# A change to a kernel

A Trainium2 kernel in raw Bass. Each change is traced through the code before it is run; then its result is given, and at the end why.

## The inputs

From the reference program:

~~~python
D_MODEL = 1024
BATCH = 1
SEQ = 1024
DEPTH = 2
HEAD_DIM = 64
RET_HEADS = 8
NSA_HEADS = 8
NSA_KV_GROUPS = 2
NSA_GROUP_SIZE = NSA_HEADS // NSA_KV_GROUPS
RET_W = RET_HEADS * HEAD_DIM
NSA_W = NSA_HEADS * HEAD_DIM
NSA_KV_W = NSA_KV_GROUPS * HEAD_DIM
N_BRANCHES = 3
EVEN_IN_W = 4 * RET_W + NSA_W + 2 * N_BRANCHES * NSA_KV_W + NSA_HEADS * N_BRANCHES
RET_CHUNK = 128
CMP_STRIDE = 16
CMP_BLOCK = 2 * CMP_STRIDE
CMP_HIDDEN = 128
SEL_BLOCK = 64
TOP_N = 8
WINDOW = 256
NSA_QBLOCK = 64
CONV_WIDTH = 3
N_GROUPS = 4
EXPERTS_PER_GROUP = 8
N_EXPERTS = N_GROUPS * EXPERTS_PER_GROUP
TOP_K_IN_GROUP = 2
D_EXPERT = 256
MOE_ROW_BLOCK = 256
N_EVEN = (DEPTH + 1) // 2
N_ODD = DEPTH // 2
RMS_EPS = 1e-6
NEG_INF = -1e30
F32 = jnp.float32
kernel_name = "hybrid_retention_nsa_shortconv_hmoe"
_drawn_inputs = setup_inputs
def setup_inputs(seed: int = 0) -> dict:
    key = jax.random.key(seed)
    k = jax.random.split(key, 24)
    nrm = lambda kk, shape, sc: jax.random.normal(kk, shape, F32) * sc
    d = HEAD_DIM
    return {
        "x": nrm(k[0], (BATCH, SEQ, D_MODEL), 1.0),
        "mix_norm_g": 1.0 + nrm(k[1], (DEPTH, D_MODEL), 0.02),
        "ffn_norm_g": 1.0 + nrm(k[2], (DEPTH, D_MODEL), 0.02),
        "ev_w_in": nrm(k[3], (N_EVEN, D_MODEL, EVEN_IN_W), D_MODEL ** -0.5),
        "ev_cmp_pe": nrm(k[4], (N_EVEN, 2, CMP_BLOCK, d), 0.1),
        "ev_w_cmp1": nrm(k[5], (N_EVEN, 2, CMP_BLOCK * d, CMP_HIDDEN), (CMP_BLOCK * d) ** -0.5),
        "ev_w_cmp2": nrm(k[6], (N_EVEN, 2, CMP_HIDDEN, d), CMP_HIDDEN ** -0.5),
        "ev_q_norm_g": 1.0 + nrm(k[7], (N_EVEN, d), 0.02),
        "ev_k_norm_g": 1.0 + nrm(k[8], (N_EVEN, N_BRANCHES, d), 0.02),
        "ev_ret_norm_g": 1.0 + nrm(k[9], (N_EVEN, d), 0.02),
        "ev_w_out": nrm(k[10], (N_EVEN, RET_W + NSA_W, D_MODEL), (RET_W + NSA_W) ** -0.5),
        "od_w_in": nrm(k[11], (N_ODD, D_MODEL, 3 * D_MODEL), D_MODEL ** -0.5),
        "od_conv_w": nrm(k[12], (N_ODD, CONV_WIDTH, D_MODEL), CONV_WIDTH ** -0.5),
        "od_conv_b": nrm(k[13], (N_ODD, D_MODEL), 0.01),
        "od_w_out": nrm(k[14], (N_ODD, D_MODEL, D_MODEL), D_MODEL ** -0.5),
        "moe_wg_group": nrm(k[15], (DEPTH, D_MODEL, N_GROUPS), D_MODEL ** -0.5),
        "moe_bg_group": nrm(k[16], (DEPTH, N_GROUPS), 0.01),
        "moe_wg_expert": nrm(k[17], (DEPTH, D_MODEL, N_EXPERTS), D_MODEL ** -0.5),
        "moe_bg_expert": nrm(k[18], (DEPTH, N_EXPERTS), 0.01),
        "moe_w_gate": nrm(k[19], (DEPTH, N_EXPERTS, D_MODEL, D_EXPERT), D_MODEL ** -0.5),
        "moe_w_up": nrm(k[20], (DEPTH, N_EXPERTS, D_MODEL, D_EXPERT), D_MODEL ** -0.5),
        "moe_w_down": nrm(k[21], (DEPTH, N_EXPERTS, D_EXPERT, D_MODEL), D_EXPERT ** -0.5),
    }
def setup_inputs(seed=0):
    import zlib
    import numpy as np
    out = dict(_drawn_inputs(seed))
    spreads = {}
    factors = {'ev_q_norm_g': 3.473, 'ev_k_norm_g': 3.525, 'od_conv_b': 3.837, 'moe_bg_group': 3.819}
    for name, (base, spread) in spreads.items():
        noise = np.random.default_rng([zlib.crc32(name.encode()), seed]).standard_normal(out[name].shape)
        drawn = base * np.exp(spread * noise) if base else spread * noise
        out[name] = __import__('jax').numpy.asarray(drawn.astype(out[name].dtype))
    for name, factor in factors.items():
        out[name] = (out[name] * factor).astype(out[name].dtype)
    return out
~~~

## The kernel

This version passes the check below. Parts that the changes do not touch are left out, as marked.

~~~python
import numpy as np
import concourse.bass as bass
from concourse import mybir
from contextlib import ExitStack
F32 = mybir.dt.float32
F32R = mybir.dt.float32r
BF16 = mybir.dt.bfloat16
I32 = mybir.dt.int32
ALU = mybir.AluOpType
ACT = mybir.ActivationFunctionType
X = mybir.AxisListType.X
ds = bass.ds
P = 128
S = 1024
D = 1024
NT = S // P
KT = D // P
HD = 64
RH = 8
NH = 8
G = 2
R = NH // G
RET_W = RH * HD
NSA_W = NH * HD
KV_W = G * HD
N_BRANCH = 3
# ... lines 27 to 32 left out
NC_ = S // CMP_STRIDE
# ... lines 34 to 42 left out
COLS = 512
class Pool_:
    ENOUGH = 80
    used_up = []
    def __init__(self, nc, name, whole=False, clear=True):
        self.nc, self.name, self.ctx, self.used, self.whole, self.clear = nc, name, ExitStack(), [], whole, clear
        if whole:
            Pool_.used_up = []
    def __enter__(self):
        return self
    def __exit__(self, *a):
        Pool_.used_up.extend(self.used)
        if (self.whole or self.clear and len(Pool_.used_up) > self.ENOUGH) and a[0] is None:
            self.nc.clear_and_free_semaphores(Pool_.used_up)
            self.nc.all_engine_barrier()
            Pool_.used_up = []
        return self.ctx.__exit__(*a)
    def sb(self, name, shape, dt=F32):
        return self.ctx.enter_context(self.nc.sbuf_tensor(f"{self.name}_{name}", shape, dt))
    def ps(self, name, shape, dt=F32):
        return self.ctx.enter_context(self.nc.psum_tensor(f"{self.name}_{name}", shape, dt))
    def sem(self, name):
        self.used.append(self.nc.alloc_semaphore(f"{self.name}_{name}"))
        return self.used[-1]
    def sems(self, name, n=2):
        return [self.sem(f"{name}{j}") for j in range(n)]
def row_of(vec, n=P):
    return bass.AP(tensor=vec.tensor, offset=vec.offset, ap=[[0, n]] + [list(x) for x in vec.ap])
# ... lines 71 to 77 stand in the diff
        ps_t = m.ps("ps_t", [P, U, KT, P])
        loaded, mixed, stored = m.sems("loaded", U), m.sems("mixed", U), m.sems("stored", U)
        summed, root_ready, normed = m.sems("summed", U), m.sems("root_ready", U), m.sems("normed", U)
        transposed, hi_ready, lo_ready = m.sems("transposed", U), m.sems("hi_ready", U), m.sems("lo_ready", U)
        gain_loaded = m.sem("gain_loaded")
        apart = m.sem("apart")
        if gain is not None:
            gains = m.sb("gains", [P, D])
            xn = m.sb("xn", [P, U, D])
# ... lines 87 to 91 left out
        if mix is not None:
            slots, gates, mix_out, region = mix
            ya = region.mix_rows(U)
            expert_rows = (ya, xn)
        rows = xn if gain is not None else xin
        with nc.Block() as block:
            @block.sync
            def _(sp):
                if gain is not None:
                    sp.dma_start(gains[:], row_of(gain)).then_inc(gain_loaded, 16)
                with sp.Fori(0, NT // U) as i:
                    for u in range(U):
                        first, second = sp.snap((U * i + u) * P), sp.snap((U * i + u) * P + S)
                        stores = sp.snap(i * 16) if mix is not None else None
                        sp.wait_ge(transposed[u], i)
                        if mix is not None:
                            sp.sem_inc(apart, 1)
                            sp.wait_ge(stored[u], stores)
                        sp.dma_start(xin[:, u, :], src[ds(first, P), :]).then_inc(loaded[u], 16)
                        if mix is not None:
                            for c, row in enumerate((first, second)):
                                sp.dma_start(expert_rows[c][:, u, :], slots[ds(row, P), :]
                                             ).then_inc(loaded[u], 16)
                    for u in range(U):
                        first = sp.snap((U * i + u) * P)
# ... lines 117 to 124 stand in the diff
            @block.scalar
            def _(act):
                if gain is not None:
                    act.wait_ge(eps_ready, 1)
                with act.Fori(0, NT // U) as i:
                    if gain is not None:
                        for u in range(U):
                            if mix is None:
                                act.wait_ge(loaded[u], 16 * i + 16)
                            else:
                                act.wait_ge(mixed[u], i + 1)
# ... lines 136 to 140 left out
                            act.activation(root[:, u:u + 1], ssq[:, u:u + 1], ACT.Sqrt, bias=eps[:],
                                           scale=1.0 / D).then_inc(root_ready[u], 1)
                    for u in range(U):
                        act.wait_ge(transposed[u], i + 1)
                        act.activation(xT_hi[:, :, ds((U * i + u) * P, P)], ps_t[:, u, :, :],
                                       ACT.Copy).then_inc(hi_ready[u], 1)
# ... lines 147 to 176 left out
            def _(pe):
                with pe.Fori(0, NT // U) as i:
                    for u in range(U):
                        pe.wait_ge(*((normed[u], i + 1) if gain is not None else (loaded[u], 16 * i + 16)))
                        pe.wait_ge(*((lo_ready[u], i) if xT_lo is not None else (hi_ready[u], i)))
# ... lines 182 to 184 left out
class Region:
    def __init__(self, m):
        self.all = m.sb("region", [P, 2 * KT * COLS])
# ... lines 188 to 191 left out
    def mixer_rows(self):
        gate, qkv, nq = NT * RET_W, 2 * 3 * RET_W, 2 * NSA_W
# ... lines 194 to 196 left out
    def mix_rows(self, n):
        return self.all[:, 0:n * D].rearrange("p (u n) -> p u n", u=n)
    def gate_up(self):
        return self.all[:, 0:2 * KT * DE].rearrange("p (j k n) -> p j k n", j=2, k=KT)
    def down(self):
        return self.all[:, 2 * KT * DE:2 * KT * DE + DE // P * D].rearrange("p (k n) -> p k n", k=DE // P)
    def rows(self):
        return self.all[:, 2 * KT * DE + DE // P * D:].rearrange("p (e n) -> p e n", e=2)
class FirstWeights:
# ... lines 206 to 216 stand in the diff
    wide = [min(COLS, width - b * COLS) for b in range(n_blocks)]
    HALF = KT // 2
    XS, BANKS = 3, 4
    with Pool_(nc, name) as m:
        raw = [region.block(b) for b in range(2)]
        xT_hi, xT_lo = m.sb("xT_hi", [P, KT, S], F32R), m.sb("xT_lo", [P, KT, S], F32R)
        w_hi = m.sb("w_hi", [P, 2, KT, COLS], F32R)
        w_lo = m.sb("w_lo", [P, 2, KT, COLS], F32R)
        xin = m.sb("xin", [P, XS, D])
        xn = m.sb("xn", [P, 2, D])
        gains = m.sb("gains", [P, D])
        stage = m.sb("stage", [P, 4, COLS])
        eps = m.sb("eps", [P, 1])
        ssq, root, rstd = (m.sb(n, [P, NT]) for n in ("ssq", "root", "rstd"))
        ps_t = m.ps("ps_t", [P, 2, KT, P])
        ps = m.ps("ps", [P, BANKS, COLS])
        gain_loaded, eps_ready = m.sem("gain_loaded"), m.sem("eps_ready")
        x_loaded, raw_loaded = m.sems("x_loaded", XS), m.sems("raw_loaded", 4)
        summed, rooted, normed, turned, x_high, x_low = (
            m.sem(n) for n in ("summed", "rooted", "normed", "turned", "x_high", "x_low"))
        hi_ready, lo_ready = m.sems("hi_ready"), m.sems("lo_ready")
        multiplied, staged = m.sem("multiplied"), m.sem("staged")
        stage_stored = m.sems("stage_stored", 4)
        w_k = w.rearrange("(k p) n -> p k n", p=P)
        with nc.Block() as block:
# ... lines 242 to 266 left out
            def _(act):
                def high(b, c):
                    at, n = slice(c * HALF, (c + 1) * HALF), wide[b]
                    act.wait_ge(raw_loaded[2 * (b % 2) + c], 16 * (b // 2 + 1))
                    if b >= 2:
                        act.wait_ge(multiplied, (b - 1) * NT)
                    act.activation(w_hi[:, b % 2, at, 0:n], raw[b % 2][:, at, 0:n], ACT.Copy).then_inc(hi_ready[b % 2], 1)
# ... lines 274 to 311 left out
            def _(dve):
                def low(b, c):
                    at, n = slice(c * HALF, (c + 1) * HALF), wide[b]
                    dve.wait_ge(hi_ready[b % 2], 2 * (b // 2) + c + 1)
                    dve.tensor_tensor(w_lo[:, b % 2, at, 0:n], raw[b % 2][:, at, 0:n],
                                      w_hi[:, b % 2, at, 0:n].bitcast(F32), ALU.subtract).then_inc(lo_ready[b % 2], 1)
# ... lines 318 to 396 left out
class ExpertData:
    def __init__(self, m, w_gate, w_up, w_down, region):
        self.first_rows = region.rows()
        self.gu, self.down, self.xg = [region.gate_up()], [region.down()], [self.first_rows[:, e, :] for e in range(2)]
        self.gu_loaded, self.down_loaded = m.sems("gu_loaded", EXPERT_BUFFERS), m.sems("down_loaded", EXPERT_BUFFERS)
        self.w_gate, self.w_up, self.w_down = w_gate, w_up, w_down
# ... lines 403 to 409 left out
    def load_gate_up(self, sp, e, buffer):
        for j, src in enumerate((self.w_gate, self.w_up)):
            sp.dma_start(self.gu[buffer][:, j, :, :],
                         src[ds(e, 1), :, :].rearrange("a (p k) n -> p (a k) n", k=KT)).then_inc(self.gu_loaded[buffer], 16)
# ... lines 414 to 417 left out
class Lists:
    def __init__(self, m, table, xn_dram):
        self.idx = m.sb("idx", [P, NE, 2], I32)
        self.loaded = m.sem("idx_loaded")
        self.gathered = m.sems("gathered", EXPERT_BUFFERS)
        self.table = table.rearrange("(s e) c -> s e c", e=NE)
        self.xn_dram = xn_dram
    def load(self, pool, w):
        pool.dma_start(self.idx[:], self.table[ds(w * P, P), :, :]).then_inc(self.loaded, 16)
        pool.wait_ge(self.loaded, w * 16 + 16)
    def gather(self, pool, e, rows, last_token):
        pool.indirect_dma_start(
# ... lines 430 to 443 stand in the diff
        xn = m.sb("xn", [P, 2, D])
        hT = m.sb("hT", [P, 2, KT, P])
        gains = m.sb("gains", [P, D])
# ... lines 447 to 463 left out
        most_f = m.sb("most_f", [P, 1])
        ps_o = m.ps("ps_o", [P, 2, D])
# ... lines 466 to 472 stand in the diff
            m.sem(n) for n in ("multiplied", "h_ready", "summed", "rooted", "normed"))
        turned, hT_ready, logits, logits_out = (m.sem(n) for n in ("turned", "hT_ready", "logits", "logits_out"))
        wr_ready = m.sem("wr_ready")
        picked, counted, counts_out, dest_ready = (m.sem(n) for n in ("picked", "counted", "counts_out", "dest_ready"))
# ... lines 477 to 489 stand in the diff
                        sp.wait_ge(normed, t - RS + 1)
                        sp.wait_ge(turned, t - RS + 1)
                    sp.dma_start(h[:, t % RS, :], residual[t * P:(t + 1) * P, :]).then_inc(res_loaded[t % RS], 16)
                for t in range(RS):
                    load_residual(t)
                sp.dma_start(gains[:], row_of(gain)).then_inc(consts_loaded, 16)
                sp.dma_start(wr[:, :, 0:NG], w_group.rearrange("(k p) n -> p k n", p=P)).then_inc(consts_loaded, 16)
                sp.dma_start(wr[:, :, NG:NL], w_expert.rearrange("(k p) n -> p k n", p=P)).then_inc(consts_loaded, 16)
                sp.dma_start(gains_T[:], gain.rearrange("(k p) -> p k", p=P), allow_slow_non_contiguous=True
                             ).then_inc(consts_loaded, 16)
                sp.dma_start(bias[:, 0:NG], row_of(b_group)).then_inc(consts_loaded, 16)
                sp.dma_start(bias[:, NG:NL], row_of(b_expert)).then_inc(consts_loaded, 16)
                sp.wait_ge(filled, 1)
                sp.dma_start(table.rearrange("(p r) c -> p (r c)", p=P), nowhere[:]).then_inc(cleared, 16)
                for t in range(NT):
                    sp.wait_ge(h_ready, 2 * t + 2)
                    sp.dma_start(stream_out[t * P:(t + 1) * P, :], h[:, t % RS, :]).then_inc(h_stored[t % RS], 16)
                    sp.wait_ge(normed, t + 1)
# ... lines 508 to 513 stand in the diff
                        data.load_down(sp, 0, 0)
                for s in range(RS):
                    sp.wait_ge(h_stored[s], 16 * len(range(s, NT, RS)))
# ... lines 517 to 519 left out
            def _(pool):
# ... lines 521 to 523 left out
                pool.tensor_copy(before_b[:], cst.before[:])
                pool.tensor_copy(ones_b[:], cst.ones[:]).then_inc(bf_ready, 1)
                last_token = pool.to_reg(S - 1)
                pool.wait_ge(w_low, 2 * CB)
# ... lines 528 to 543 left out
            def _(act):
                def high(p):
                    b, c = divmod(p, 2)
                    at = slice(c * HALF, (c + 1) * HALF)
                    act.wait_ge(raw_loaded[p], 16)
                    act.activation(w_hi[:, b, at, :], raw[b][:, at, :], ACT.Copy).then_inc(w_high, 1)
                def squares(t):
# ... lines 551 to 555 left out
                    act.activation(root[:, t:t + 1], ssq[:, t:t + 1], ACT.Sqrt, bias=eps[:], scale=1.0 / D).then_inc(rooted, 1)
                def take_turned(t):
                    act.wait_ge(turned, t + 1)
# ... lines 559 to 569 stand in the diff
                act.activation(e2, den, ACT.Exp).then_inc(exps, 1)
            @block.vector
            def _(dve):
                def low(p):
                    b, c = divmod(p, 2)
                    at = slice(c * HALF, (c + 1) * HALF)
                    dve.wait_ge(w_high, p + 1)
                    dve.tensor_tensor(w_lo[:, b, at, :], raw[b][:, at, :], w_hi[:, b, at, :].bitcast(F32), ALU.subtract
                                      ).then_inc(w_low, 1)
                def add_residual(t, b):
                    at = slice(b * COLS, (b + 1) * COLS)
                    dve.wait_ge(multiplied, 2 * t + b + 1)
                    if b == 0:
                        dve.wait_ge(res_loaded[t % RS], 16 * (t // RS + 1))
                    dve.tensor_tensor(h[:, t % RS, at], ps_o[:, t % 2, at], h[:, t % RS, at], ALU.add).then_inc(h_ready, 1)
# ... lines 585 to 627 left out
                def place(t):
                    dve.wait_ge(counted, t + 1)
                    dve.scalar_tensor_tensor(pos[:, t, :], ps_c[:, 0, 0:NE], float(NE), cst.iota[:, 0:NE], ALU.mult, ALU.add
                                             ).then_inc(counts_out, 1)
                    dve.drain()
                    for c in range(2):
                        dve.tensor_tensor(v32[:, t, :], chosen[:, c, t, :], pos[:, t, :], ALU.mult)
                        dve.drain()
# ... lines 636 to 648 stand in the diff
                    if t:
                        place(t - 1)
# ... lines 651 to 653 left out
                dve.tensor_tensor(t4[:], lg[:, :, 0:NG], top.unsqueeze(2).to_broadcast([P, NT, NG]), ALU.subtract)
                dve.tensor_tensor(den, second, best, ALU.subtract).then_inc(shifted, 1)
# ... lines 656 to 658 left out
                dve.tensor_copy(most[:], most_f[:])
# ... lines 660 to 664 left out
                dve.reciprocal(gates[:, 0:NT], least)
                dve.drain()
                dve.tensor_tensor(gates[:, NT:2 * NT], e2, gates[:, 0:NT], ALU.mult)
                dve.drain()
            @block.tensor
            def _(pe):
# ... lines 671 to 688 stand in the diff
                def router(t):
                    pe.wait_ge(hT_ready, t + 1)
# ... lines 691 to 695 left out
                def count(t):
                    pe.wait_ge(picked, t + 1)
                    pe.wait_ge(counts_out, t)
                    for j in range(t + 1):
# ... lines 700 to 711 stand in the diff
                    if t:
                        router(t - 1)
# ... lines 714 to 724 left out
def experts(nc, name, data, lists, slots, most, ident):
    U, B = 8, EXPERT_BUFFERS
    STEPS = NE // U
    with Pool_(nc, name) as m:
        gu_hi, gu_lo = (m.sb(n, [P, KT, 2 * DE], F32R) for n in ("gu_hi", "gu_lo"))
        d_hi, d_lo = (m.sb(n, [P, DE // P, D], F32R) for n in ("d_hi", "d_lo"))
        x_hi, x_lo = (m.sb(n, [P, 2, KT, P], F32R) for n in ("x_hi", "x_lo"))
# ... lines 732 to 737 left out
        ps_t = m.ps("ps_t", [P, 2, 2 * P])
        ps_y = m.ps("ps_y", [P, D])
        xg, w_gu, w_d, gu_loaded, down_loaded = data.xg, data.gu, data.down, data.gu_loaded, data.down_loaded
        HALF = KT // 2
# ... lines 742 to 746 left out
        zeroed, x_turned = m.sem("zeroed"), m.sems("x_turned", B)
# ... lines 748 to 752 left out
        h_turned, h_hi_ready, h_lo_ready, y_out = (m.sem(n) for n in ("h_turned", "h_hi_ready", "h_lo_ready", "y_out"))
# ... lines 754 to 777 left out
        with nc.Block() as block:
# ... lines 779 to 890 left out
            def _(act):
                def high(n, u, piece):
                    if piece == FIRST:
                        act.wait_ge(gu_loaded[u % B], 32 * uses(n, u) + 32)
                    if piece == DOWN:
                        act.wait_ge(down_loaded[u % B], 16 * uses(n, u) + 16)
                    act.wait_ge(piece_used[piece], n * U + u)
                    hi, _, raw = pieces[piece]
                    act.activation(hi, raw(u % B), ACT.Copy).then_inc(piece_hi[piece], 1)
# ... lines 900 to 937 left out
            def _(dve):
                def low(n, u, piece):
                    dve.wait_ge(piece_hi[piece], n * U + (u + 1))
                    hi, lo, raw = pieces[piece]
                    dve.tensor_tensor(lo, raw(u % B), hi.bitcast(F32), ALU.subtract).then_inc(piece_lo[piece], 1)
# ... lines 943 to 988 left out
def gated_conv(nc, name, xT_hi, xT_lo, w, conv_w, conv_b, zT_hi, zT_lo, ahead, region):
    PARTS = (1, 2, 0)
    with Pool_(nc, name) as m:
        raw = region.conv_weights()
        w_hi = m.sb("w_hi", [P, 3, KT, P], F32R)
        w_lo = m.sb("w_lo", [P, 3, KT, P], F32R)
# ... lines 995 to 1001 left out
        raw_loaded, hi_ready, lo_ready = m.sems("raw_loaded", 3), m.sems("hi_ready", 3), m.sems("lo_ready", 3)
        product, taps_loaded = m.sems("product", 3), m.sem("taps_loaded")
        apart = m.sem("apart")
        c_out, u_ready, z_ready, z_hi, z_lo = (m.sem(n) for n in ("c_out", "u_ready", "z_ready", "z_hi", "z_lo"))
        w_k = w.rearrange("(k p) n -> p k n", p=P)
        with nc.Block() as block:
            @block.sync
            def _(sp):
# ... lines 1010 to 1014 left out
                with sp.Fori(0, KT) as i:
                    for j in range(3):
                        col = sp.snap(i * P + PARTS[j] * D)
# ... lines 1018 to 1024 stand in the diff
                    act.wait_ge(raw_loaded[j], 16 * i + 16)
                    act.wait_ge(product[j], i)
                    act.activation(w_hi[:, j, :, :], raw[:, j, :, :], ACT.Copy).then_inc(hi_ready[j], 1)
                def body(i, more):
                    for j in (1, 2):
                        high(i, j)
                    act.wait_ge(product[0], i + 1)
                    act.wait_ge(u_ready, i)
                    act.activation(c_sb[:], ps[:, 0, :], ACT.Copy).then_inc(c_out, 1)
                    if more:
                        high(i + 1, 0)
                    act.wait_ge(z_ready, i + 1)
                    act.activation(zT_hi[:, ds(i, 1), :], z_sb[:].unsqueeze(1), ACT.Copy).then_inc(z_hi, 1)
# ... lines 1038 to 1042 left out
            def _(dve):
                def low(i, j):
                    dve.wait_ge(hi_ready[j], i + 1)
                    dve.tensor_tensor(w_lo[:, j, :, :], raw[:, j, :, :], w_hi[:, j, :, :].bitcast(F32),
                                      ALU.subtract).then_inc(lo_ready[j], 1)
# ... lines 1048 to 1086 left out
def shape_constants():
    f = np.float32
    con = {}
# ... lines 1090 to 1104 left out
def retention_and_rows(nc, name, proj, ret_gain, q_gain, k_gains, cst, con, keep, y_out, region):
    PAIRS = RH // 2
# ... lines 1107 to 1110 left out
    with Pool_(nc, name) as m:
# ... lines 1112 to 1136 left out
        ps_t = m.ps("ps_t", [P, 2, PAIRS, P])
# ... lines 1138 to 1144 left out
        scored, decayed, y_taken = (m.sem(n) for n in ("scored", "decayed", "y_taken"))
# ... lines 1146 to 1148 left out
        y_done, stored = m.sem("y_done"), m.sems("stored")
# ... lines 1150 to 1394 left out
def sparse_prepare(nc, name, k_gains, pe, w1, w2, cst, keep):
    with Pool_(nc, name) as m:
        eps = m.sb("eps", [P, 1])
        with Pool_(nc, name + "C") as s:
# ... lines 1399 to 1411 left out
            ps_t = s.ps("ps_t", [HD, G, NC_])
# ... lines 1413 to 1417 left out
            with nc.Block() as block:
# ... lines 1419 to 1475 left out
                def _(dve):
# ... lines 1477 to 1504 left out
                    for a in range(2):
                        rows = slice(a * HD, (a + 1) * HD)
                        dve.tensor_copy(keep.v_cmp[rows, :, a * HD:(a + 1) * HD], ps_k[rows, :, :])
                    dve.drain()
    with Pool_(nc, name + "S") as s:
# ... lines 1510 to 1517 left out
        scored, shifted, exped, prob_ready = (s.sem(n) for n in ("scored", "shifted", "exped", "prob_ready"))
        with Pool_(nc, name + "S1") as b1:
            ps = b1.ps("ps", [P, NT, NH, NC_])
            with nc.Block() as block:
# ... lines 1522 to 1539 left out
                def _(dve):
                    n = BATCH * NH
                    def shift(b):
                        at = slice(b * BATCH, (b + 1) * BATCH)
                        m_b = mx[:, b * n:(b + 1) * n]
                        src = ps[:, at, :, :].rearrange("p t h n -> p (t h) n")
# ... lines 1546 to 1597 left out
        with Pool_(nc, name + "S2") as b2:
            pT = b2.sb("pT", [P, 2, NH // 2, P])
            ps_p = b2.ps("ps_p", [P, 2, NH // 2, P])
            ps_o = b2.ps("ps_o", [P, 2, NSA_W])
# ... lines 1602 to 1604 left out
            with nc.Block() as block:
# ... lines 1606 to 1627 left out
                def _(act):
                    act.activation(keep.gate[:], keep.gate[:], ACT.Exp, scale=-1.0).then_inc(g_exp, 1)
                    for t in range(NT):
# ... lines 1631 to 1633 left out
                        act.activation(pT[:, t % 2, :, :], ps_p[:, t % 2, :, :], ACT.Copy).then_inc(pT_ready[t % 2], 1)
                @block.vector
                def _(dve):
# ... lines 1637 to 1641 left out
                    for t in range(NT):
                        dve.wait_ge(o_done[t % 2], t // 2 + 1)
                        g_cmp = keep.gate[:, t, :].rearrange("p (h b) -> p h b", b=N_BRANCH)[:, :, 0]
                        dve.tensor_tensor(keep.o[:, t, :].rearrange("p (h d) -> p h d", d=HD),
# ... lines 1646 to 1652 stand in the diff
    ALL = HD + KEY_EXT
    CAUSAL_T = 2 * P + NT * NC_
    pairs = [(t, g) for t in range(NT) for g in range(G)]
# ... lines 1656 to 1659 left out
    EXT_ROWS, LOW = "ext", "low"
    def maxima(n):
        t = pairs[n][0]
        two = [(0, 1), (2, 3)]
        sel = two if t + 1 <= COLS // P else [(h,) for h in range(R)]
# ... lines 1665 to 1682 left out
    with Pool_(nc, name) as m:
# ... lines 1684 to 1687 left out
        prob = m.sb("prob", [P, 4, COLS])
        low = m.sb("low", [P, 2, 2, R])
# ... lines 1690 to 1692 left out
        ps_m = m.ps("ps_m", [P, 2, 2, COLS])
        ps_s = m.ps("ps_s", [P, 2, COLS])
        ps_o = m.ps("ps_o", [P, 2, COLS])
        k_high, q_high, k_low, q_low = (m.sem(n) for n in ("k_high", "q_high", "k_low", "q_low"))
# ... lines 1697 to 1703 stand in the diff
            @block.tensor
            def _(pe):
# ... lines 1706 to 1799 left out
            def _(act):
                def high(t):
                    at = slice(t * P, (t + 1) * P)
                    act.activation(KP[0:HD, :, :, at], keep.kT[:, :, :, at], ACT.Copy).then_inc(k_high, 1)
                    if t >= 2:
                        act.wait_ge(scored, n_chunks[2 * t - 2])
                    act.activation(QP[0:HD, t % 2, :, :], keep.qT[0:HD, t * NH:(t + 1) * NH, :], ACT.Copy).then_inc(q_high, 1)
# ... lines 1807 to 1839 left out
            def _(dve):
                def reduce(q):
# ... lines 1842 to 1845 left out
                    if len(hs) == 1:
                        src = ps_m[:, q % 2, :, :].rearrange("p a n -> p (a n)")[:, 0:tiles * P]
                    else:
                        src = ps_m[:, q % 2, :, 0:tiles * P]
# ... lines 1850 to 1866 left out
                def mix(n, b):
# ... lines 1868 to 1870 left out
                    gates = keep.gate[:, t, :].rearrange("p (h j) -> p h j", j=N_BRANCH)[:, heads(g), b + 1]
# ... lines 1872 to 1878 left out
                    dve.tensor_tensor(o, o, part[:], ALU.add).then_inc(mixed, 1)
# ... lines 1880 to 1882 left out
                for q, some in enumerate(jobs_of[0]):
# ... lines 1884 to 1886 left out
                for n, (t, g) in enumerate(pairs):
# ... lines 1888 to 1892 left out
                    mix(n, SELB)
                    if g == 0 and t + 1 < NT:
                        lows(t + 1)
# ... lines 1896 to 1905 stand in the diff
    tok = np.arange(S).reshape(NT, P).T
    j = np.arange(NS)
    away = (SEL * j[None, None, :] - tok[:, :, None]).astype(f)
    rows = np.concatenate([slopes[None, None, :, None] * away[:, :, None, :],
                           np.broadcast_to(slopes[None, None, :, None], (P, NT, NH, 1))], axis=3)
    con["q_rows"] = rows.reshape(P, -1)
    def key_rows(at):
        return np.concatenate([(at[None, :] // SEL == j[:, None]), (at % SEL)[None, :] * (at < S)[None, :]], axis=0)
    con["key_rows"] = key_rows(np.arange(S))
    con["cmp_rows"] = key_rows(np.arange(NC_) * CMP_STRIDE + 2 * CMP_STRIDE - 1)
    q_block = tok[:, :, None] // SEL
    forced = (j == 0) | (j == q_block) | (j == q_block - 1)
    con["forced"] = np.where(forced, 1e3, np.where(SEL * j <= tok[:, :, None], 0.0, -1e3)).reshape(P, -1)
# ... lines 1919 to 1928 left out
    con["ext"] = ext.reshape(P, -1)
# ... lines 1930 to 1934 left out
    for b in range(2):
        key_ext[EXT + b * R:EXT + (b + 1) * R, b] = 1.0
# ... lines 1937 to 1943 stand in the diff
        self.kT = m.sb("kT", [HD, 2, G, S])
        self.ext = m.sb("ext", [P, NT, NH, EXT])
        self.key_ext = m.sb("key_ext", [HD + KEY_EXT, 2, S])
        self.kcT = m.sb("kcT", [QR, G, NC_])
        self.qT = m.sb("qT", [QR, NT * NH, P])
        self.forced = m.sb("forced", [P, NT, NS])
# ... lines 1950 to 1963 stand in the diff
        slots = dram("slots", [2 * S, D])
        with Pool_(nc, "all", whole=True) as top:
            cst = Constants(top)
            gates = top.sb("gates", [P, 2 * NT])
            most = top.sb("most", [P, 1], I32)
            region = Region(top)
            with nc.Block() as block:
                constants(nc, cst, block)
            def expert_data(layer, m, region):
                return ExpertData(m, a["moe_w_gate"][layer, :, :, :], a["moe_w_up"][layer, :, :, :],
                                  a["moe_w_down"][layer, :, :, :], region)
            def moe(layer, data, lists):
# ... lines 1976 to 2004 stand in the diff
                with Pool_(nc, "oddz") as m:
                    zT_hi, zT_lo = m.sb("zT_hi", [P, KT, S], F32R), m.sb("zT_lo", [P, KT, S], F32R)
                    ahead = FirstWeights(m, a["od_w_out"][0, :, :], region)
                    with Pool_(nc, "oddx") as x:
                        xT_hi, xT_lo = x.sb("xT_hi", [P, KT, S], F32R), x.sb("xT_lo", [P, KT, S], F32R)
                        norm_transpose(nc, "mn1", stream[0], cst.ident, xT_hi, xT_lo, gain=a["mix_norm_g"][1, :],
# ... lines 2011 to 2017 stand in the diff
    with Pool_(nc, name) as m:
        rows = m.sb("rows", [P, NT, D])
        ya = m.sb("ya", [P, 2, 2, D])
        loaded, mixed, stored = m.sems("loaded", NT), m.sem("mixed"), m.sem("stored")
        with nc.Block() as block:
            @block.sync
            def _(sp):
                for t in range(NT):
                    sp.dma_start(rows[:, t, :], src[t * P:(t + 1) * P, :]).then_inc(loaded[t], 16)
                    if t >= 2:
                        sp.wait_ge(mixed, t - 1)
                    for c in range(2):
                        at = c * S + t * P
                        sp.dma_start(ya[:, t % 2, c, :], slots[at:at + P, :]).then_inc(loaded[t], 16)
            @block.vector
            def _(dve):
                for t in range(NT):
                    dve.wait_ge(loaded[t], 48)
# ... lines 2036 to 2040 left out
                    last.then_inc(mixed, 1)
# ... lines 2042 to 2047 left out
class Constants:
    def __init__(self, m):
        self.ident, self.ones, self.before = (m.sb(n, [P, P]) for n in ("ident", "ones", "before"))
        self.iota, self.iota_i = m.sb("iota", [P, 64]), m.sb("iota_i", [P, 64], I32)
# ... lines 2052 to 2054 left out
def kernel(**inputs):
# ... lines 2056 to 2063 left out
    con = {n: given(f"con_{n}", v) for n, v in sparse_constants(shape_constants()).items()}
# ... lines 2065 to 2068 left out
~~~

## The check

Each version is built for the chip and then run in the instruction-level simulator with its race detector on. The run must end, and the outputs must be finite and agree with the reference within bounds. A version can fail by a data race, a semaphore race, a deadlock, NaN or inf, wrong values, a read of memory that it has not written, or a refusal by the build. The simulator fills memory that was never written with NaN and refuses most reads of bytes that still belong to an earlier tile. The race detector takes semaphore waits and drains, with what follows from them, as order. Queue order serves between TensorE's matmuls and transposes, except in the row-tile case below; on another engine it does not order a compute instruction's write after an earlier compute instruction's read, whatever the distance. It also counts as data races, when nothing orders them, two engines on one PSUM bank and 32-partition quadrant, reads included; two matmuls from different row tiles of one tiling mode into one bank and quadrant; and two Pool instructions in which different Q7 cores both read or both write the same 16 partitions, the cores being counted from each operand's start partition. A wait on an engine's compute instruction covers its earlier compute instructions. Most reads of SBUF or PSUM bytes last written under another tensor's name are refused, padding included.

## Change 1, to the kernel above

~~~diff
--- before.py
+++ after.py
@@ -71,7 +71,7 @@
 def warm_up(pe, bank, a, b, n=18):
     for _ in range(n):
         pe.matmul(bank, a, b, start=True, stop=True)
-def norm_transpose(nc, name, src, ident, xT_hi, xT_lo=None, gain=None, mix=None, ahead=None):
+def norm_transpose(nc, name, src, ident, xT_hi, xT_lo=None, gain=None, mix=None):
     U = 4
     with Pool_(nc, name) as m:
         xin = m.sb("xin", [P, U, D])
@@ -117,8 +117,6 @@
                         if mix is not None:
                             sp.wait_ge(mixed[u], i + 1)
                             sp.dma_start(mix_out[ds(first, P), :], xin[:, u, :]).then_inc(stored[u], 16)
-                if ahead is not None:
-                    ahead.load(sp)
                 if mix is not None:
                     for u in range(U):
                         sp.wait_ge(stored[u], 16 * (NT // U))
@@ -206,11 +204,11 @@
     def __init__(self, m, w, region):
         self.w_k = w.rearrange("(k p) n -> p k n", p=P)
         self.raw = [region.block(b) for b in range(2)]
-        self.loaded = m.sems("first_loaded")
-    def load(self, sp):
+        self.loaded = m.sems("first_loaded", 4)
+    def load(self, sp, b):
         for c in range(2):
             at = slice(c * (KT // 2), (c + 1) * (KT // 2))
-            sp.dma_start(self.raw[0][:, at, :], self.w_k[:, at, 0:COLS]).then_inc(self.loaded[c], 16)
+            sp.dma_start(self.raw[b][:, at, :], self.w_k[:, at, b * COLS:(b + 1) * COLS]).then_inc(self.loaded[2 * b + c], 16)
 def norm_project(nc, name, src, gain, w, width, out, cst, region):
     full = width // COLS
     n_blocks = -(-width // COLS)
@@ -430,14 +428,20 @@
             out=rows, out_offset=None, in_=self.xn_dram,
             in_offset=bass.IndirectOffsetOnAxis(ap=self.idx[:, e, 0:1], axis=0),
             bounds_check=last_token, oob_is_err=False).then_inc(self.gathered[e % EXPERT_BUFFERS], 16)
-def project_and_route(nc, name, xT_hi, xT_lo, w, ahead, residual, stream_out, gain, w_group, b_group, w_expert, b_expert,
-                      xn_dram, table, gates, most, cst, data, lists):
+def project_and_route(nc, name, xT_hi, xT_lo, ahead, residual, stream_out, gain, w_group, b_group, w_expert, b_expert,
+                      xn_dram, table, gates, most, cst, data, lists, rows=None):
     NL = NG + NE
     HALF = KT // 2
     CB = D // COLS
     RS = 3
     with Pool_(nc, name) as m:
         raw = ahead.raw
+        if rows is not None:
+            attended, mixer = rows
+            retained = m.sb("retained", [P, 2, RET_W])
+            x_hi, x_lo = m.sb("x_hi", [P, 2, KT, P], F32R), m.sb("x_lo", [P, 2, KT, P], F32R)
+            retained_loaded = m.sems("retained_loaded")
+            x_turned, x_high, x_low = m.sem("x_turned"), m.sem("x_high"), m.sem("x_low")
         w_hi = m.sb("w_hi", [P, CB, KT, COLS], F32R)
         w_lo = m.sb("w_lo", [P, CB, KT, COLS], F32R)
         h = m.sb("h", [P, RS, D])
@@ -466,7 +470,7 @@
         ps_t = m.ps("ps_t", [P, KT, P])
         ps_l = m.ps("ps_l", [P, 2, COLS // 2])
         ps_c = m.ps("ps_c", [P, 2, COLS // 2])
-        raw_loaded = ahead.loaded + m.sems("raw_loaded")
+        raw_loaded = ahead.loaded
         w_high, w_low, consts_loaded = m.sem("w_high"), m.sem("w_low"), m.sem("consts_loaded")
         res_loaded, h_stored, xn_stored = m.sems("res_loaded", RS), m.sems("h_stored", RS), m.sems("xn_stored", 2)
         multiplied, h_ready, summed, rooted, normed = (
@@ -477,13 +481,18 @@
         eps_ready, bf_ready, filled, cleared, coded, listed = (
             m.sem(n) for n in ("eps_ready", "bf_ready", "filled", "cleared", "coded", "listed"))
         shifted, exps = m.sem("shifted"), m.sem("exps")
-        w_k = w.rearrange("(k p) n -> p k n", p=P)
         with nc.Block() as block:
             @block.sync
             def _(sp):
-                for c in range(2):
-                    at = slice(c * HALF, (c + 1) * HALF)
-                    sp.dma_start(raw[1][:, at, :], w_k[:, at, COLS:2 * COLS]).then_inc(raw_loaded[2 + c], 16)
+                def load_retained(t):
+                    if t >= 2:
+                        sp.wait_ge(x_turned, t - 1)
+                    sp.dma_start(retained[:, t % 2, :], mixer[t * P:(t + 1) * P, :]).then_inc(retained_loaded[t % 2], 16)
+                if rows is not None:
+                    load_retained(0)
+                    load_retained(1)
+                else:
+                    ahead.load(sp, 1)
                 def load_residual(t):
                     if t >= RS:
                         sp.wait_ge(h_stored[t % RS], 16 * (t // RS))
@@ -508,6 +517,8 @@
                     sp.dma_start(xn_dram[t * P:(t + 1) * P, :], xn[:, t % 2, :]).then_inc(xn_stored[t % 2], 16)
                     if t + RS < NT:
                         load_residual(t + RS)
+                    if rows is not None and t + 2 < NT:
+                        load_retained(t + 2)
                     if t == 0:
                         sp.wait_ge(w_low, 2 * CB)
                         data.load_gate_up(sp, 0, 0)
@@ -559,11 +570,26 @@
                     if t >= 2:
                         act.wait_ge(logits, t - 1)
                     act.activation(hT[:, t % 2, :, :], ps_t[:], ACT.Copy).then_inc(hT_ready, 1)
-                for p in range(2 * CB):
-                    high(p)
+                def take_rows(t):
+                    act.wait_ge(x_turned, t + 1)
+                    if t >= 2:
+                        act.wait_ge(multiplied, 2 * (t - 2) + 2)
+                    act.activation(x_hi[:, t % 2, :, :], ps_t[:], ACT.Copy).then_inc(x_high, 1)
+                if rows is not None:
+                    high(0)
+                    take_rows(0)
+                    high(1)
+                    high(2)
+                    high(3)
+                    take_rows(1)
+                else:
+                    for p in range(2 * CB):
+                        high(p)
                 act.wait_ge(eps_ready, 1)
                 for t in range(NT):
                     take_turned(t)
+                    if rows is not None and t + 2 < NT:
+                        take_rows(t + 2)
                     squares(t)
                 act.wait_ge(shifted, 1)
                 act.activation(e4[:], t4[:], ACT.Exp).then_inc(exps, 1)
@@ -636,13 +662,22 @@
                         dve.tensor_reduce(dest_f[:, c, t:t + 1], v32[:, t, :], X, ALU.add)
                         dve.drain()
                     dve.tensor_copy(dest[:, :, t], dest_f[:, :, t]).then_inc(dest_ready, 1)
+                def rest_of_rows(t):
+                    dve.wait_ge(x_high, t + 1)
+                    dve.tensor_tensor(x_lo[:, t % 2, :, :], ps_t[:], x_hi[:, t % 2, :, :].bitcast(F32), ALU.subtract
+                                      ).then_inc(x_low, 1)
                 dve.memset(eps[:], EPS).then_inc(eps_ready, 1)
-                for p in range(2 * CB):
+                low(0)
+                if rows is not None:
+                    rest_of_rows(0)
+                for p in range(1, 2 * CB):
                     low(p)
                 dve.wait_ge(consts_loaded, 16 * 6)
                 dve.tensor_tensor(wr[:], wr[:], gains_T[:].unsqueeze(2).to_broadcast([P, KT, NL]), ALU.mult).then_inc(wr_ready, 1)
                 for t in range(NT):
                     add_residual(t, 0)
+                    if rows is not None and t + 1 < NT:
+                        rest_of_rows(t + 1)
                     if t:
                         choose(t - 1)
                     add_residual(t, 1)
@@ -671,18 +706,33 @@
                 def multiply(t, b, half):
                     if half == 0 and t >= 2:
                         pe.wait_ge(h_ready, 2 * (t - 2) + b + 1)
-                    at, cols = slice(t * P, (t + 1) * P), slice(b * COLS, (b + 1) * COLS)
+                    cols = slice(b * COLS, (b + 1) * COLS)
                     if t == 0:
                         pe.wait_ge(w_low, 2 * b + half + 1)
+                    if rows is not None:
+                        hi, lo = x_hi[:, t % 2, :, :], x_lo[:, t % 2, :, :]
+                        pe.wait_ge(x_low, t + 1)
+                    else:
+                        hi, lo = xT_hi[:, :, t * P:(t + 1) * P], xT_lo[:, :, t * P:(t + 1) * P]
                     for k in range(half * HALF, (half + 1) * HALF):
-                        for j, (a, w_part) in enumerate(((xT_hi, w_hi), (xT_hi, w_lo), (xT_lo, w_hi))):
-                            last = pe.matmul(ps_o[:, t % 2, cols], a[:, k, at], w_part[:, b, k, :],
+                        for j, (a, w_part) in enumerate(((hi, w_hi), (hi, w_lo), (lo, w_hi))):
+                            last = pe.matmul(ps_o[:, t % 2, cols], a[:, k, :], w_part[:, b, k, :],
                                              start=(k == 0 and j == 0), stop=(k == KT - 1 and j == 2))
                     if half == 1:
                         last.then_inc(multiplied, 1)
+                def turn_rows(t):
+                    pe.wait_ge(retained_loaded[t % 2], 16 * (t // 2 + 1))
+                    pe.wait_ge(hT_ready, max(0, t - 1))
+                    pe.wait_ge(x_low, t)
+                    for k in range(KT):
+                        here = retained[:, t % 2, k * P:(k + 1) * P] if k < RET_W // P else attended[:, t, k * P - RET_W:(k + 1) * P - RET_W]
+                        last = pe.transpose(ps_t[:, k, :], here, cst.ident[:])
+                    last.then_inc(x_turned, 1)
                 def turn(t):
                     pe.wait_ge(h_ready, 2 * t + 2)
                     pe.wait_ge(hT_ready, t)
+                    if rows is not None:
+                        pe.wait_ge(x_low, min(NT, t + 2))
                     for k in range(KT):
                         last = pe.transpose(ps_t[:, k, :], h[:, t % RS, k * P:(k + 1) * P], cst.ident[:])
                     last.then_inc(turned, 1)
@@ -700,12 +750,18 @@
                         last = pe.matmul(ps_c[:, 0, 0:NE], before_b[:] if j == 0 else ones_b[:], both[:, t - j, :],
                                          start=(j == 0), stop=(j == t))
                     last.then_inc(counted, 1)
-                warm_up(pe, ps_o[:, 1, 0:COLS], xT_hi[:, 0, 0:P], xT_hi[:, 0, 0:COLS], 12)
+                if rows is not None:
+                    warm_up(pe, ps_o[:, 1, 0:P], cst.ident[:], cst.ident[:], 24)
+                    turn_rows(0)
+                else:
+                    warm_up(pe, ps_o[:, 1, 0:COLS], xT_hi[:, 0, 0:P], xT_hi[:, 0, 0:COLS], 12)
                 for t in range(NT):
                     multiply(t, 0, 0)
                     if t:
                         turn(t - 1)
                     multiply(t, 0, 1)
+                    if rows is not None and t + 1 < NT:
+                        turn_rows(t + 1)
                     if t == 1:
                         pe.wait_ge(wr_ready, 1)
                         pe.wait_ge(bf_ready, 1)
@@ -1018,7 +1074,7 @@
                         sp.wait_ge(lo_ready[j], i)
                         sp.sem_inc(apart, 1)
                         sp.dma_start(raw[:, j, :, :], w_k[:, :, ds(col, P)]).then_inc(raw_loaded[j], 16)
-                ahead.load(sp)
+                ahead.load(sp, 0)
             @block.scalar
             def _(act):
                 def high(i, j):
@@ -1646,7 +1702,7 @@
                                           ps_o[:, t % 2, :].rearrange("p (h d) -> p h d", d=HD),
                                           g_cmp.unsqueeze(2).to_broadcast([P, NH, HD]), ALU.mult).then_inc(o_taken[t % 2], 1)
                     dve.drain()
-def sparse_attend(nc, name, cst, keep, y_out):
+def sparse_attend(nc, name, cst, keep, ahead):
     FAR = WINDOW // P
     SELB, WINB = 0, 1
     TOP = HD + EXT
@@ -1697,7 +1753,7 @@
         keys_copied, queries_copied = m.sem("keys_copied"), m.sem("queries_copied")
         ext_turned, ext_ready = m.sem("ext_turned"), m.sem("ext_ready")
         compared, reduced, low_turned, low_ready = (m.sem(n) for n in ("compared", "reduced", "low_turned", "low_ready"))
-        scored, exped, weighted, mixed, stored = (m.sem(n) for n in ("scored", "exped", "weighted", "mixed", "stored"))
+        scored, exped, weighted, mixed = (m.sem(n) for n in ("scored", "exped", "weighted", "mixed"))
         def heads(g):
             return slice(g * R, (g + 1) * R)
         with nc.Block() as block:
@@ -1896,10 +1952,8 @@
                     mix(n, WINB)
             @block.sync
             def _(sp):
-                for t in range(NT):
-                    sp.wait_ge(mixed, 2 * G * (t + 1))
-                    sp.dma_start(y_out[t * P:(t + 1) * P, RET_W:RET_W + NSA_W], keep.o[:, t, :]).then_inc(stored, 16)
-                sp.wait_ge(stored, 16 * NT)
+                for b in range(2):
+                    ahead.load(sp, b)
 def sparse_constants(con):
     f = np.float32
     slopes = f(2) ** (f(-8) * np.arange(1, NH + 1, dtype=f) / f(NH))
@@ -1937,7 +1991,7 @@
     con["key_ext"] = key_ext.reshape(KEY_EXT, -1)
     return {k: np.ascontiguousarray(v, dtype=f) for k, v in con.items()}
 class Kept:
-    def __init__(self, m):
+    def __init__(self, m, o):
         self.v_all = m.sb("v", [P, NT * 2 * G * (HD + 1) + P])
         self.v = self.v_all[:, 0:NT * 2 * G * (HD + 1)].rearrange("p (t b g d) -> p t b g d", b=2, g=G, d=HD + 1)
         self.gate = m.sb("gate", [P, NT, NH * N_BRANCH])
@@ -1950,14 +2004,14 @@
         self.masks = m.sb("masks", [P, 4 * P + NT * NC_], BF16)
         self.ident_b = m.sb("ident_b", [P, P], BF16)
         self.v_cmp = m.sb("v_cmp", [P, G, 2 * HD])
-        self.o = m.sb("o", [P, NT, NSA_W])
+        self.o = o
 def trunk(nc, a, con, out):
     ctx = ExitStack()
     with ctx:
         def dram(name, shape, dt=F32):
             return nc.dram_tensor(name, shape, dt).ap()
         proj = dram("proj", [S, IN_W])
-        mixer = dram("mixer", [S, D])
+        mixer = dram("mixer", [S, RET_W])
         stream = [dram(f"stream{j}", [S, D]) for j in range(3)]
         xn = dram("xn", [S, D])
         table = dram("table", [NE * CAP, 2], I32)
@@ -1976,29 +2030,28 @@
                 with Pool_(nc, f"experts{layer}") as m:
                     data.take_rest(m)
                     experts(nc, f"ex{layer}", data, lists, slots, most, cst.ident)
-            def route(layer, name, xT_hi, xT_lo, w, ahead, residual, data, lists):
-                project_and_route(nc, name, xT_hi, xT_lo, w, ahead, residual, stream[2 * layer], a["ffn_norm_g"][layer, :],
+            def route(layer, name, xT_hi, xT_lo, ahead, residual, data, lists, rows=None):
+                project_and_route(nc, name, xT_hi, xT_lo, ahead, residual, stream[2 * layer], a["ffn_norm_g"][layer, :],
                                   a["moe_wg_group"][layer, :, :], a["moe_bg_group"][layer, :],
                                   a["moe_wg_expert"][layer, :, :], a["moe_bg_expert"][layer, :], xn, table, gates, most, cst,
-                                  data, lists)
+                                  data, lists, rows)
             with Pool_(nc, "in") as m:
                 norm_project(nc, "in0", a["x"][0, :, :], a["mix_norm_g"][0, :], a["ev_w_in"][0, :, :], IN_W, proj, cst, region)
-            with Pool_(nc, "mix0") as m:
-                keep = Kept(m)
-                with Pool_(nc, "raw") as raw:
-                    keep.kvc2 = raw.sb("kvc2", [P, 2, NT, G, 2, HD])
-                    retention_and_rows(nc, "ret", proj, a["ev_ret_norm_g"][0, :], a["ev_q_norm_g"][0, :],
-                                       a["ev_k_norm_g"][0, :, :], cst, con, keep, mixer, region)
-                    sparse_prepare(nc, "prep", a["ev_k_norm_g"][0, :, :], a["ev_cmp_pe"][0, :, :, :],
-                                   a["ev_w_cmp1"][0, :, :, :], a["ev_w_cmp2"][0, :, :, :], cst, keep)
-                sparse_attend(nc, "att", cst, keep, mixer)
             with Pool_(nc, "even") as held:
                 lists, data = Lists(held, table, xn), expert_data(0, held, region)
-                with Pool_(nc, "out") as m:
-                    xT_hi, xT_lo = m.sb("xT_hi", [P, KT, S], F32R), m.sb("xT_lo", [P, KT, S], F32R)
-                    ahead = FirstWeights(m, a["ev_w_out"][0, :, :], region)
-                    norm_transpose(nc, "tr0", mixer, cst.ident, xT_hi, xT_lo, ahead=ahead)
-                    route(0, "out0", xT_hi, xT_lo, a["ev_w_out"][0, :, :], ahead, a["x"][0, :, :], data, lists)
+                ahead = FirstWeights(held, a["ev_w_out"][0, :, :], region)
+                with Pool_(nc, "mixed") as r:
+                    attended = r.sb("attended", [P, NT, NSA_W])
+                    with Pool_(nc, "mix0") as m:
+                        keep = Kept(m, attended)
+                        with Pool_(nc, "raw") as raw:
+                            keep.kvc2 = raw.sb("kvc2", [P, 2, NT, G, 2, HD])
+                            retention_and_rows(nc, "ret", proj, a["ev_ret_norm_g"][0, :], a["ev_q_norm_g"][0, :],
+                                               a["ev_k_norm_g"][0, :, :], cst, con, keep, mixer, region)
+                            sparse_prepare(nc, "prep", a["ev_k_norm_g"][0, :, :], a["ev_cmp_pe"][0, :, :, :],
+                                           a["ev_w_cmp1"][0, :, :, :], a["ev_w_cmp2"][0, :, :, :], cst, keep)
+                        sparse_attend(nc, "att", cst, keep, ahead)
+                    route(0, "out0", None, None, ahead, a["x"][0, :, :], data, lists, rows=(attended, mixer))
                 moe(0, data, lists)
             with Pool_(nc, "odd") as held:
                 lists, data = Lists(held, table, xn), expert_data(1, held, region)
@@ -2011,7 +2064,7 @@
                                        mix=(slots, gates, stream[1], region))
                         gated_conv(nc, "conv", xT_hi, xT_lo, a["od_w_in"][0, :, :], a["od_conv_w"][0, :, :],
                                    a["od_conv_b"][0, :], zT_hi, zT_lo, ahead, region)
-                    route(1, "out1", zT_hi, zT_lo, a["od_w_out"][0, :, :], ahead, stream[1], data, lists)
+                    route(1, "out1", zT_hi, zT_lo, ahead, stream[1], data, lists)
                 moe(1, data, lists)
             finish(nc, "end", stream[2], slots, gates, out)
 def finish(nc, name, src, slots, gates, out):
~~~

### Trace

1. Hunks in order.
   - `norm_transpose` loses `ahead` and its SP load.
   - `FirstWeights` gets four semaphores and `load(sp, b)` per block.
   - `project_and_route` gains `rows`: buffers `retained` (2 slots, 4 KiB), `x_hi`/`x_lo` (2 slots, 8 KiB each), and semaphores `retained_loaded`, `x_turned`, `x_high`, `x_low`.
   - SP gets `load_retained`; ACT gets `take_rows`; DVE gets `rest_of_rows`; PE gets `turn_rows`, which shares `ps_t` with `turn`.
   - `gated_conv` calls `ahead.load(sp, 0)`.
   - `sparse_attend` loses its stores and the wait on `stored`, and loads both weight blocks.
   - `Kept` takes `o` from outside; `mixer` becomes [S, 512]; `trunk` is re-nested.

2. Weight loads. Route 0: both blocks are loaded in `sparse_attend`, and semaphores 0 to 3 each reach 16. Route 1: block 0 comes from `gated_conv`, block 1 from the else branch. `act.wait_ge(raw_loaded[p], 16)` with p = 2b + c matches `self.loaded[2 * b + c]`. The semaphores belong to `held`, which is still open, so a clear of `used_up` does not touch them. `sparse_attend` is not passed `region`, so no printed line there competes for those bytes.

3. Space in route 0. `xT_hi` and `xT_lo` were 32 KiB each per partition, 64 KiB together. The replacements are 16 KiB (`attended`) + 4 + 16 = 36 KiB, so this phase shrinks. During `mix0` the earlier `held` adds the 256-byte `idx`; that phase's total cannot be formed from the printed lines.

4. Removed waits in `sparse_attend`. SP's `sp.wait_ge(mixed, 2 * G * (t + 1))` has gone, and DVE ends on `mix(n, WINB)` with no drain printed behind it. Is the last write of `attended` complete before `turn_rows` reads it in the next block? What the end of a `Block` does is not printed. It stays a possible race, not a certain one.

5. Indices. `turn_rows` takes k = 0..3 from `retained[:, t % 2, k*128:...]` (512 columns) and k = 4..7 from `attended[:, t, 0..511]`. Both operands and `cst.ident` are fp32. `x_hi` is written by ACT as F32R and `x_lo` by DVE with one PSUM input. These are legal for their engines and match the `w_hi`/`w_lo` handling.

6. Sharing of `ps_t`. PE order is turn_rows(0), turn_rows(1), turn(0), turn_rows(2), turn(1), turn_rows(3), and so on.
   - turn_rows(1) waits `x_low` 1; turn(0) waits `x_low` 2.
   - turn_rows(2) waits `hT_ready` 1 and `x_low` 2; turn(1) waits `x_low` 3.
   - turn_rows(7) waits `hT_ready` 6 and `x_low` 7; turn(7) waits `x_low` 8.
   
   Each overwrite follows the preceding reader. DVE reads only after `x_high`, so ACT's read is finished and the two do not collide on the bank.

7. Slots of `x_hi`. take_rows(2) waits `multiplied` 2, meaning tile 0 is done. rest_of_rows(2) follows `x_high` 3, so `x_lo` slot 0 inherits that order. This holds for every later t.

8. Does the new order on ACT agree with SP? The ACT loop at t = 0 reads `take_turned(0)`, `take_rows(2)`, `squares(0)`. take_rows(2) begins `act.wait_ge(x_turned, t + 1)`, hence 3. Only turn_rows(2) brings `x_turned` to 3. It runs in PE's loop at t = 1 and begins `pe.wait_ge(retained_loaded[t % 2], 16 * (t // 2 + 1))`, hence slot 0 at 32.

9. Who brings `retained_loaded[0]` to 32? load_retained(0) gives 16 before the loop and load_retained(1) goes to slot 1. The next increment is load_retained(2), issued in SP's loop at t = 0. It stands after `sp.wait_ge(h_ready, 2)`, then `sp.wait_ge(normed, t + 1)`, hence `normed` 1. SP runs its waits in order, so the load cannot be issued earlier.

10. Who brings `normed` to 1? The increment's line is left out. SP waits for it just before storing `xn[:, t % 2, :]` to `xn_dram`, the rows that the experts gather, so it marks the normalised row as written. Normalising row tile 0 needs the root of its mean square: `act.activation(root[:, t:t + 1], ssq[:, t:t + 1], ACT.Sqrt, ...).then_inc(rooted, 1)`. That line stands after `def squares(t)` and before `def take_turned(t)`. The ACT loop calls only `take_turned`, `take_rows` and `squares`, so the root of tile 0 is reached through squares(0), behind take_rows(2).

11. The cycle with values: ACT at take_rows(2) waits `x_turned` 3; PE at turn_rows(2) waits `retained_loaded[0]` 32; SP waits `normed` 1 before load_retained(2); the normalisation waits `rooted` 1; `rooted` 1 comes from squares(0), queued behind take_rows(2). Could another order break it? Each engine's list is fixed, and the prologue loads only two tiles into two slots. No printed line supplies the third tile first.

12. Is the point reached? turn_rows(0) and turn_rows(1) use the preloaded slots, and the high and low halves complete. add_residual(0, 0) sees `multiplied` 1, rest_of_rows(1) sees `x_high` 2, and add_residual(0, 1) makes `h_ready` 2. turn(0) passes and ACT's take_turned(0) finishes. SP stores tile 0 of `h` and stops at `normed`. Nothing earlier blocks, so the stop comes in the first trip. SP's w_low wait and expert loads lie further down and play no part.

13. Route 1 has `rows` None: `take_rows` and `load_retained` are skipped there, so it is free of the cycle, but route 0 runs first.

14. Weighing. The possible race of step 4 may well close. The circular wait of step 11 holds on every schedule; its one inferred link is that `xn` is normalised with the root taken in `squares`. The forecast is that the kernel hangs in the first route, in tile 0.

Verdict before the run: it deadlocks (chance of passing: 4 in 100).

### Result

The version deadlocked.

~~~text
DeadlockException: Deadlock detected!
simulate(): machine quiescent with 6 timeline(s) still parked — deadlock:
  Core 0: SP waits for DVE, DVE waits for ACT, ACT waits for PE, PE waits for SP.
  The program has branches, so an instruction said to be still to come may never run.
  Core 0: SP is stuck at I-6019 (DMACopy, kernel.py:517): out0_normed (Sem153) is 0 and must be >= 1. DVE I-6286 (TensorScalarPtr, kernel.py:615) would add 1, but comes 2 instructions after I-6284, where DVE is stuck; 7 more instructions would add to it.
  Core 0: DVE is stuck at I-6284 (Reciprocal, kernel.py:613): out0_rooted (Sem152) is 0 and must be >= 1. ACT I-6188 (Activation, kernel.py:567) would add 1, but comes 4 instructions after I-6183, where ACT is stuck; 7 more instructions would add to it.
  Core 0: ACT is stuck at I-6183 (EventSemaphore, just before kernel.py:577): out0_x_turned (Sem118) is 2 and must be >= 3. PE I-6944 (Matmult, kernel.py:729) would add 1, but comes 8 instructions after I-6936, where PE is stuck; 5 more instructions would add to it.
  Core 0: PE is stuck at I-6936 (EventSemaphore, just before kernel.py:729): out0_retained_loaded0 (Sem116) is 16 and must be >= 32. SP I-6025 (DMACopy, kernel.py:490) would add 16, but comes 3 instructions after I-6019, where SP is stuck; 2 more instructions would add to it.
  Core 0: PL is stuck at I-6104 (RegisterMove, just before kernel.py:545): out0_dest_ready (Sem162) is 0 and must be >= 1. DVE I-6345 (TensorCopy, kernel.py:664) would add 1, but comes 56 instructions after I-6284, where DVE is stuck; 7 more instructions would add to it.
~~~

## Trying a fix

Step 11 found it: `out0_x_turned` 2 of 3, `out0_retained_loaded0` 16 of 32, `out0_normed` 0 and `out0_rooted` 0. The repair issues `load_retained(t + 2)` before SP's `normed` wait; it needs only `x_turned` t + 1. Step 4's open race gets a DVE drain.

~~~diff
--- before.py
+++ after.py
@@ -512,4 +512,6 @@
                 sp.dma_start(table.rearrange("(p r) c -> p (r c)", p=P), nowhere[:]).then_inc(cleared, 16)
                 for t in range(NT):
+                    if rows is not None and t + 2 < NT:
+                        load_retained(t + 2)
                     sp.wait_ge(h_ready, 2 * t + 2)
                     sp.dma_start(stream_out[t * P:(t + 1) * P, :], h[:, t % RS, :]).then_inc(h_stored[t % RS], 16)
@@ -518,6 +520,4 @@
                     if t + RS < NT:
                         load_residual(t + RS)
-                    if rows is not None and t + 2 < NT:
-                        load_retained(t + 2)
                     if t == 0:
                         sp.wait_ge(w_low, 2 * CB)
@@ -1951,4 +1951,5 @@
                         lows(t + 1)
                     mix(n, WINB)
+                dve.drain()
             @block.sync
             def _(sp):
~~~

Tile 2 is now loaded once `x_turned` is 1, so turn_rows(2), take_rows(2) and squares(0) follow without `normed`. Later trips need only `normed` t for tile t + 2, which squares(t - 1) already supplies. The slot keeps its `x_turned` guard. The drain stands behind the last write of `attended`. Remaining risks are the left-out engine orders and a fault in later tiles that the hang hid; a pass is likely. Chance of passing: 82 in 100.

The patched version passed the check.

The run confirms that the moved load opens the cycle: the patch cures the hang and keeps the two slots and the change whole (not run on a chip). "Later trips need only `normed` t" is false: SP also passes `h_ready`, `turned` and `h_stored` waits and, once, `w_low` 4. The DVE drain was never tested alone, so it is not proven needed. Calling `squares(t)` before `take_rows(t + 2)` may be another place to mend; it was not run, and part of `squares` is left out.

## Why change 1 failed

The rule comes from the code and the message: each engine issues its list in order, so a wait must be satisfiable without later entries of a list it blocks. Before the change `xT_hi` and `xT_lo` were complete when the block began, so no multiply took its operands from a load in SP's loop. On a chip a hang is to be expected too: the Trainium skill lists an unsatisfiable set of semaphore waits as a usual cause of a kernel hang (chip not run).

The trace in hindsight. The forecast of a deadlock was right, by the right cause: steps 8 to 11 decided it. Step 2 is false for route 1: "The semaphores belong to `held`". There `ahead` is built from the `oddz` pool `m`; it is still open around `route(1, ...)`, so the conclusion stands. Step 10 inferred the hidden `normed` increment; the message confirms it. Step 4's doubt about `attended` without the `mixed` wait does not rest on the end of a block alone: `turn_rows(7)` waits `x_low` 7, which DVE raises behind every `mix`, and neither run shows what the end of a block alone would order.

To carry over. When a prefetch for tile t + 2 is placed in a load queue behind a wait on tile t's result, check whether another engine's list needs that prefetched tile before it issues the work that produces tile t's result; write the waits out as a cycle for the first trip.
